# A change to a kernel

A Trainium2 kernel in raw Bass. Each change is traced through the code before it is run; then its result is given, and at the end why.

## The inputs

From the reference program:

~~~python
D_MODEL = 1024
BATCH = 1
SEQ = 1024
DEPTH = 2
N_META = 16
N_A_LAYERS = DEPTH // 2
N_B_LAYERS = DEPTH - N_A_LAYERS
POOL_WINDOWS = (2, 4, 8, 16)
N_POOL_GROUPS = len(POOL_WINDOWS)
POOL_GROUP_DIM = D_MODEL // N_POOL_GROUPS
HEAD_DIM = 64
N_Q_HEADS = D_MODEL // HEAD_DIM
N_KV_HEADS = max(1, N_Q_HEADS // 8)
GROUP = N_Q_HEADS // N_KV_HEADS
ATTN_DIM = N_Q_HEADS * HEAD_DIM
KV_DIM = N_KV_HEADS * HEAD_DIM
WINDOW = 128
BLOCK = 128
N_BUCKETS = 32
MAX_DISTANCE = 128
D_FF = (((8 * D_MODEL + 2) // 3 + 255) // 256) * 256
EPS = 1e-6
PAD_FRONT = (-N_META) % BLOCK
DEPTH_2 = 1
D_MIX = D_MODEL
D_A = D_MIX // 2
D_B = D_MIX - D_A
HEAD_A = 64
G_A = D_A // HEAD_A
HEAD_B = 64
H_B = D_B // HEAD_B
CHUNK = 128
DECAY_RANK = 64
ICLR_RANK = 64
LN_EPS = 1e-5
GN_EPS = 64e-5
ALPHA = (2 * DEPTH_2) ** 0.25
BETA = (8 * DEPTH_2) ** -0.25
N_COLS_A = 3 * D_A
N_COLS_B = 4 * D_B + DECAY_RANK + ICLR_RANK
N_COLS = N_COLS_A + N_COLS_B
_drawn_inputs = setup_inputs
def setup_inputs(seed=0):
    out = dict(first_inputs(seed))
    for name, value in second_inputs(seed + 1).items():
        if name != "x":
            out[name + "_2"] = value
    return out
def setup_inputs(seed=0):
    import zlib
    import numpy as np
    out = dict(_drawn_inputs(seed))
    spreads = {}
    factors = {'b_k': 24.984,
     'b_q': 3.522,
     'sinks': 8.0,
     'ln_v_g_2': 6.254,
     'ln_v_b_2': 28.554,
     'w_up_2': 4.854,
     'k_k_2': 25.876,
     'gn_g_2': 8.0,
     'gn_b_2': 42.921,
     'ln_b_2': 2.858,
     'b_spatial_2': 3.606}
    for name, (base, spread) in spreads.items():
        noise = np.random.default_rng([zlib.crc32(name.encode()), seed]).standard_normal(out[name].shape)
        drawn = base * np.exp(spread * noise) if base else spread * noise
        out[name] = __import__('jax').numpy.asarray(drawn.astype(out[name].dtype))
    for name, factor in factors.items():
        out[name] = (out[name] * factor).astype(out[name].dtype)
    return out
~~~

## The kernel

This version passes the check below. Parts that the changes do not touch are left out, as marked.

~~~python
import concourse.bass as bass
from concourse import mybir
from contextlib import ExitStack, contextmanager
from itertools import count, groupby
f32 = mybir.dt.float32
f32r = mybir.dt.float32r
ALU = mybir.AluOpType
ACT = mybir.ActivationFunctionType
P = 128
D = 1024
KC = D // P
SEQ = 1024
META = 16
NT = SEQ // P
TOK = META + SEQ
# ... lines 16 to 21 left out
HD = 64
PAD = P - META
# ... lines 24 to 33 left out
C_HOT = C_MPREV + 4 * META
# ... lines 35 to 39 left out
C_IND = C_CAUS + P
C_BACK = C_IND + 4 * 8
C_TRIX64 = C_BACK + 4 * P
# ... lines 43 to 51 left out
DA = 512
GA = DA // HD
COLS_A = 3 * DA
NB = 17
# ... lines 56 to 123 left out
class Builder:
    def __init__(self, nc, ctx, ins, out):
        self.nc, self.ctx, self.ins, self.out = nc, ctx, ins, out
        self.eps = self.sb(ctx, "eps", [P, 1])
        self.ident = self.sb(ctx, "identity", [P, P])
# ... lines 129 to 136 left out
        self.Y = self.sb(ctx, "Y", [P, NT + 1, D])
# ... lines 138 to 145 left out
    def sb(self, ctx, name, shape, dt=f32, side="left"):
        return ctx.enter_context(self.nc.sbuf_tensor(name, shape, dt, side=side))
    def ps(self, ctx, name, shape, dt=f32):
        return ctx.enter_context(self.nc.psum_tensor(name, shape, dt))
    def sem(self, ctx, name):
        handle = ctx.enter_context(self.nc.semaphore(name))
        self.scopes[-1].append(handle)
        return handle
    @contextmanager
    def stage(self, within=False):
        with ExitStack() as ctx:
            self.scopes.append([])
            yield ctx
            used = self.scopes.pop()
            if within:
                self.scopes[-1].extend(used)
            elif used:
                nums = sorted({handle.num for handle in used})
                runs = [list(run) for _, run in groupby(nums, key=lambda n, i=count(): n - next(i))]
                with self.nc.Block() as block:
                    @block.gpsimd
                    def _(pool):
                        for run in runs:
                            pool.sem_clear(range(run[0], run[-1] + 1))
    def alloc_x(self, ctx, name, tokens, side="left"):
# ... lines 171 to 173 left out
        self.XH = self.sb(ctx, name + "XH", [P, KC, tokens], f32r, side)
        self.XL = self.sb(ctx, name + "XL", [P, KC, tokens], f32r, side)
# ... lines 176 to 182 left out
def pool_stage(b, fetch, residual, store, post_gain, pre_gain, bias):
    nc, ins = b.nc, b.ins
# ... lines 185 to 188 left out
    with b.stage() as ctx:
        cst = b.sb(ctx, "pool_constants", [P, C_HOT])
# ... lines 191 to 196 left out
        scale = b.sb(ctx, "pool_scale_rows", [P, D])
# ... lines 198 to 206 left out
        tp = b.ps(ctx, "pool_tp", [P, KC, P])
# ... lines 208 to 214 left out
        def cols(t):
            return slice(TILES_META[t][0], TILES_META[t][0] + TILES_META[t][1])
        def placed(x, t):
            if t == 0:
                return x.rearrange("p k (i w) -> p k i w", i=2)[:, :, :, 0:META // 2]
            at = P * (t - 1) + (META // 2 if t <= 4 else META)
# ... lines 221 to 229 left out
        with nc.Block() as block:
# ... lines 231 to 263 left out
            def _(pool):
                pool.memset(b.eps[:, :], EPS).then_inc(s["eps"], 1)
                pool.wait_ge(s["eps"], 1)
                bias.gpsimd(pool)
                pool.wait_ge(s["bands"], 16)
                for t in range(N):
                    pool.wait_ge(s["rs"], t + 1)
                    if t >= 3:
                        pool.wait_ge(s["pt"], t - 1)
                    src = cst[0:rows(t), C_BAND:C_MBAND] if t else cst[0:META, C_MBAND:C_HOT]
                    pool.tensor_scalar(bs[0:rows(t), t % 3, 0:src.shape[1]], src, st[0:rows(t), 2, t:t + 1], None, ALU.mult).then_inc(s["bs"], 1)
# ... lines 275 to 312 left out
            def _(dve):
# ... lines 314 to 316 left out
                def low(t):
                    if 0 <= t < N:
                        dve.wait_ge(s["xh"], t + 1)
                        dve.tensor_tensor(placed(b.XL, t), gathered(turned(t), t), placed(b.XH, t).bitcast(f32), ALU.subtract).then_inc(s["xl"], 1)
# ... lines 321 to 422 left out
class Tail:
    STEPS = 5
    def __init__(self, b, ctx, name, tiles, residual, store, post_gain, pre_gain=None, modulate=None, cols=None,
                 ready=None, junk=None, tp=None, sole=False, loads=2, slots=2, lag_2=2, lag_h=3, lag_l=None):
# ... lines 427 to 430 left out
        self.cols = cols or (lambda t: slice(tiles[t][0], tiles[t][0] + tiles[t][1]))
# ... lines 432 to 438 left out
        self.scale = b.sb(ctx, name + "scale", [P, KC]) if modulate else None
# ... lines 440 to 442 left out
        self.tp = tp if tp is not None else b.ps(ctx, name + "tp", [P, slots, KC, P])
# ... lines 444 to 507 left out
        s, st, Y = self.s, self.st, self.b.Y
# ... lines 509 to 528 left out
    def scalar_high(self, act, t):
        s = self.s
        if 0 <= t < self.N:
# ... lines 532 to 536 left out
            for i, f in enumerate(self._halves(t)):
                act.wait_ge(s["tp"], t + i + 1)
                if self.modulate:
                    for k in range(f.start, f.stop):
# ... lines 541 to 544 left out
                        act.activation(self.xn[:, t % 2, P * k:P * (k + 1)], self.tp[:, t % self.slots, k, 0:r], ACT.Identity,
                                       bias=self.shift[:, k:k + 1], scale=self.scale[:, k:k + 1]).then_inc(s["xf"], 1)
# ... lines 547 to 564 left out
        s, st, Y = self.s, self.st, self.b.Y
# ... lines 566 to 587 left out
        s, st, Y, xn = self.s, self.st, self.b.Y, self.xn
# ... lines 589 to 636 left out
def strassen_ffn(b, fetch, name, layer, off, NS, make_tail, first_gain):
    nc, ins = b.nc, b.ins
# ... lines 639 to 650 left out
    with b.stage() as ctx:
        ps = b.ps(ctx, name + "ps", [P, 8, 512])
# ... lines 653 to 669 left out
        Y = b.Y[:, :, :].rearrange("p t d -> p (t d)")
# ... lines 671 to 673 left out
        raw, low, high = (rawE_plain[:, :, :], rawO), (lowE[:, :, :], lowO), (highE[:, :, :], highO)
# ... lines 675 to 678 left out
        def cache(j):
            x, at = (xh_flat, j) if j < in_h else (xl_flat, j - in_h)
# ... lines 681 to 694 left out
        tp = ps[:, bank_b[0]:bank_b[0] + 4].rearrange("p (s c) (f t) -> p s (c f) t", s=2, t=P)
# ... lines 696 to 802 left out
        with nc.Block() as block:
# ... lines 804 to 946 left out
            def _(pool):
                if off:
                    def gather(par, i, h_at, used):
                        pool.wait_ge(s["h"], h_at)
                        pool.wait_ge(s["meta"], used)
                        pool.tensor_copy(mt[:, par, META // 2 * i:META // 2 * (i + 1)], tm[:, par, 1 + i, 0, 0:META // 2]).then_inc(s["mt"], 1)
                    for q in range(2):
                        for i in range(2):
                            pool.wait_ge(s["h"], 2 * q + i + 1)
                            pool.tensor_copy(mt[:, q, META // 2 * i:META // 2 * (i + 1)], tm[:, 0, 1 + i, 0, 0:META // 2]).then_inc(s["mt"], 1)
                    def pair(m):
                        for par in range(2):
                            for i in range(2):
                                gather(par, i, 4 * m + 2 * par + i + 5, m + 2)
                    for m in range(N // 2):
                        pair(m)
# ... lines 963 to 1127 left out
            def _(dve):
# ... lines 1129 to 1163 left out
                    dve.tensor_tensor(sx[:, n, 1], sx_plain[:, n, 1], sx[:, n, 0].bitcast(f32), ALU.subtract).then_inc(s["sl"], 1)
# ... lines 1165 to 1182 left out
                def at(m, par):
# ... lines 1184 to 1252 left out
                    dve.tensor_tensor(quarter(b.XL, 0, 1), s2, quarter(b.XH, 0, 1).bitcast(f32), ALU.subtract).then_inc(s["sl"], 1)
# ... lines 1254 to 1351 left out
            def _(pe):
# ... lines 1353 to 1366 left out
                def meta_down(par, strip, first):
                    for x in range(2):
                        at = 32 * (strip + x)
# ... lines 1370 to 1453 left out
                def emptied(p, t):
                    if p == "P2" and off and t >= 2:
                        pe.wait_ge(s["c"], 3 * N)
                    if p == "P1":
                        pe.wait_ge(s["c"], 3 * N)
                        pe.wait_ge(s["g2"], N)
                        if off:
                            pe.wait_ge(s["mout"], 2)
                    if p in ("P5", "P3", "P7"):
                        pe.wait_ge(s["ev"], {"P5": 0, "P3": 4, "P7": 8}[p] + t + 1)
                    if p in ("P6", "P4"):
                        pe.wait_ge(s["acc"], {"P6": 0, "P4": 8}[p] + t + 1)
# ... lines 1466 to 1474 left out
                for n in range(LAST):
# ... lines 1476 to 1497 left out
                    if off and n == 7:
                        pe.wait_ge(s["strips"], 4)
                        for y in range(2):
                            if y:
                                pe.wait_ge(s["msum"], 2)
                            for x in range(2):
                                at = slice(32 * x + 64 * y, 32 * x + 64 * y + META)
# ... lines 1505 to 1529 left out
def project_features(b, fetch, name, chunks, small, evac_act, evac_dve=None, raws=3, guests=(), banks=4, within=False, ready_split=False):
    M = len(chunks)
    units = [(m, n, c0, w) for m in range(M) for n, (c0, w) in enumerate(chunks[m][1])]
# ... lines 1533 to 1535 left out
    for m, (_, _, gain) in enumerate(chunks):
# ... lines 1537 to 1561 left out
            def _(sp):
                for i in range(2, PIECES):
                    sp.dma_start(pieces[i], chunks[0][0][:, pair(i)]).then_inc(s_piece[i], 16)
                for dst, src in small:
                    sp.dma_start(dst, src).then_inc(s["small"], 16)
                for m in range(M):
                    if m >= raws:
                        sp.wait_ge(s["lo"], ready(m - raws))
                    if m:
                        sp.dma_start(raw[:, m % raws], chunks[m][0]).then_inc(s[f"r{m % raws}"], 16)
                    for guest in guests:
                        guest.sync(sp, m)
                fetch(sp)
                for guest in guests:
                    guest.sync(sp, M)
            @block.gpsimd
            def _(pool):
                for guest in guests:
                    guest.gpsimd(pool)
# ... lines 1581 to 1653 left out
            def _(pe):
                done = s["dve"] if evac_dve else s["act"]
                for m in range(M):
                    for guest in guests:
                        guest.tensor(pe, m)
                    if m:
                        pe.wait_ge(s["lo"], ready(m))
                    for us in ([of[0]] if m == 0 else [[u] for u in of[m]]):
                        for k in range(KC):
                            if m == 0 and k % 2 == 0 and k // 2 >= BEGIN:
                                pe.wait_ge(s["lo"], k // 2 - BEGIN + 1)
                            wh, wl = wH[:, m % 2, k], wL[:, m % 2, k]
                            if m == 0 and k // 2 < BEGIN:
                                wh, wl = (x[:, P * k:P * (k + 1)] for x in (b.first_high, b.first_low))
                            for u in us:
                                _, n, c0, w = units[u]
                                if u >= banks and k == 0:
                                    pe.wait_ge(done, u - banks + 1)
                                o = pr[:, u % banks, 0:w]
                                xh, xl = b.XH[:, k, c0:c0 + w], b.XL[:, k, c0:c0 + w]
                                pe.matmul(o, wh, xh, start=(k == 0), stop=False)
                                pe.matmul(o, wh, xl, start=False, stop=False)
                                last = pe.matmul(o, wl, xh, start=False, stop=(k == KC - 1))
                                if k == KC - 1:
                                    last.then_inc(s["unit"], 1)
                for guest in guests:
                    guest.tensor(pe, M)
# ... lines 1681 to 1697 left out
            def _(sp):
                for i in range(parts * NP):
                    c, k = i // NP, 2 * (i % NP)
                    if i >= raws:
                        sp.wait_ge(s["lo"], i - raws + 2 - BEGIN)
                    if i == 0:
                        sp.dma_start(lone[1], src[:, 1, 512 * order[0]:512 * (order[0] + 1)]).then_inc(s["k1"], 16)
                    else:
                        sp.dma_start(raw[:, i % raws], src[:, k:k + 2, 512 * order[c]:512 * (order[c] + 1)]).then_inc(s[f"r{i % raws}"], 16)
                    if i == 0:
                        for dst, a in small:
                            sp.dma_start(dst, a).then_inc(s["small"], 16)
                fetch(sp)
                if side:
                    side.sync(sp)
                if tail:
                    tail.load_gains(sp)
                    tail.sync(sp)
            @block.gpsimd
            def _(pool):
                if side:
                    side.gpsimd(pool)
                if tail:
                    tail.gpsimd(pool)
# ... lines 1722 to 1833 left out
class BiasTable:
    W = 3 * P
    COPIES = 16
    def __init__(self, b):
        self.b = b
        self.table = b.nc.dram_tensor("bias_table", [HEADS, P, self.W], f32, kind="Internal").ap()
# ... lines 1840 to 1847 left out
        ins = self.b.ins
# ... lines 1849 to 1868 left out
    def emptied(self, pe):
        pe.wait_ge(self.s_ge, 1)
# ... lines 1871 to 1889 left out
        Y = b.Y[:, :, :].rearrange("p t d -> p (t d)")
# ... lines 1891 to 1898 left out
        ins, s = self.b.ins, self.s
# ... lines 1900 to 1929 left out
            dve.scalar_tensor_tensor(self.acc, self.w[k % 2], self.cs[:, k:k + 1], self.acc, ALU.mult, ALU.add).then_inc(s["sum"], 1)
# ... lines 1931 to 1981 left out
def attention_stage(b, KT, V, QT, bias_rows, sinks):
# ... lines 1983 to 1985 left out
    with b.stage() as ctx:
# ... lines 1987 to 1992 left out
        tp = b.ps(ctx, "attn_tp", [P, 2, 4, P])
# ... lines 1994 to 2069 left out
            def _(pool):
                for u in range(U):
                    i = u % 4
                    pool.wait_ge(s["rd"], u + 1)
                    share = rden[:, i].rearrange("p (e o) -> p e o", o=1).broadcast_to([P, 2, 2 * P])
                    pool.tensor_tensor(pr[:, i, :, 0:2 * P], pr[:, i, :, 0:2 * P], share, ALU.mult).then_inc(s["pn"], 1)
            @block.scalar
            def _(act):
                for k in range(1, LAST):
                    if k < U + 1:
                        u = k - 1
                        i = u % 4
                        if u == 0:
                            act.wait_ge(s["less"], 2)
                        if u >= 4:
                            act.wait_ge(s["tp"], u - 3)
                            act.wait_ge(s["rd"], u - 3)
                        for e in range(2):
                            act.wait_ge(s["max"], 2 * u + e + 1)
                            act.activation(pr[:, i, e], lg[:, u % NP, e], ACT.Exp, bias=nm[:, i, e:e + 1], scale=-1.0, accum_out=den[:, i, e:e + 1]).then_inc(s["exp"], 1)
                    if 3 <= k < U + 3:
                        u = k - 3
                        act.wait_ge(s["tp"], u + 1)
                        if u >= 2:
                            act.wait_ge(s["pv"], u - 1)
                        act.activation(pT[:, u % 2], tp[:, u % 2], ACT.Copy).then_inc(s["pT"], 1)
                    if 4 <= k < U + 4:
                        u = k - 4
                        n, p, _ = unit(u)
                        act.wait_ge(s["pv"], u + 1)
                        act.activation(b.XH[:, p, P * n:P * (n + 1)], op[:, u % 2, 0:P], ACT.Copy).then_inc(s["xh"], 1)
def fetch_gate(b, sp, layer):
    b.fetch_first(sp, b.ins["w_gate_up"][layer][0][:, 0:4])
def layer1_mixer(b, residual_out, x1, ada_rows, bias_table):
    ins = b.ins
    with b.stage() as ctx:
# ... lines 2106 to 2110 left out
        with b.stage() as c2:
# ... lines 2112 to 2115 left out
            bv = b.sb(c2, "bv", [P, 1])
# ... lines 2117 to 2124 left out
            bias = BiasGuest(b, c2, bias_table.table, bias_rows, sinks)
            bias.end = len(chunks)
            ada = AdaGuest(b, c2, ada_rows, len(chunks) - 1)
            def evac(act, m, n, c0, w, bank, _, u):
                cols = slice(P + c0, P + c0 + w) if c0 < SEQ else slice(PAD, P)
# ... lines 2130 to 2157 left out
        self.sq = b.sb(ctx, "sq", [P, NT, DA])
        self.gv = b.sb(ctx, "gv", [P, DA])
        self.bv = b.sb(ctx, "bv_ln", [P, DA])
        self.ws = b.sb(ctx, "ws", [P, GA, P])
        self.bs = b.sb(ctx, "bs", [P, GA])
        self.eps = b.sb(ctx, "ln_eps", [P, 1])
# ... lines 2164 to 2167 left out
        ins, s_in = self.b.ins, self.s["in"]
# ... lines 2169 to 2176 left out
        pool.tensor_tensor(self.sq[:, :, :], self.V, self.V, ALU.mult).then_inc(s["sq"], 1)
# ... lines 2178 to 2233 left out
class GateGuest(Guest):
# ... lines 2235 to 2237 left out
        self.b, self.PB, self.out_a, self.bonus_out, self.gate_out = b, PB, out_a, bonus_out, gate_out
        self.a = b.Y[:, 0:4]
        self.lw = b.Y[:, 4:8].rearrange("p a (t f) -> p (a t) f", f=DA)
        self.low = PB[:, 16]
        self.up, self.w0 = PB[:, 15, 0:DA], PB[:, 15, DA:2 * DA]
        self.part = PB[:, 8]
        self.sq = (PB[:, 9], PB[:, 10])
        self.sd = PB[:, 11, 0:256]
        self.rn = (PB[:, 11, 256:512], PB[:, 11, 512:768])
        self.staged = (PB[:, 16], b.Y[:, NT])
        self.cols = b.sb(ctx, "gate_cols", [P, 5, 4])
        self.blk = b.sb(ctx, "blk", [P, P])
        self.ind = b.sb(ctx, "kk_ind", [P, 32])
        self.back = b.sb(ctx, "kk_back", [P, P])
        self.eps = b.sb(ctx, "kk_eps", [P, 1])
# ... lines 2253 to 2273 left out
        ins, s = self.b.ins, self.s
# ... lines 2275 to 2298 left out
    def gpsimd(self, pool):
        pool.memset(self.eps[:, :], 1e-12).then_inc(self.s["eps"], 1)
    def scalar_step(self, act, m):
        s, gp, cols = self.s, self.gp, self.cols
        if m == 1:
            act.wait_ge(self.units["dve"], 2)
            act.activation(self.low[0:HD], self.low[0:HD], ACT.Tanh).then_inc(s["th"], 1)
        if 2 <= m < 6:
# ... lines 2307 to 2310 left out
            for h in range(2):
                act.activation(self.a[:, c, 512 * h:512 * (h + 1)], gp[:, 2 * h + 1], ACT.Sigmoid, bias=cols[:, 0, c:c + 1]).then_inc(s["rate"], 1)
# ... lines 2313 to 2315 left out
        if 4 <= m < 8:
            c = m - 4
            act.wait_ge(s["eps"], 1)
            act.wait_ge(s["ind"], c + 1)
            if c:
                act.wait_ge(s["rn"], c)
            act.activation(self.sd, gp[:, 4, 0:256], ACT.Sqrt, bias=self.eps[:, :]).then_inc(s["sd"], 1)
        if 3 <= m < 7:
# ... lines 2324 to 2327 left out
            act.wait_ge(self.units["dve"], 2 * (1 + c) + 2)
            act.activation(self.PB[:, 12 + c], self.PB[:, 4 + c], ACT.Copy, scale=cols[:, 1, c:c + 1]).then_inc(s["raw"], 1)
            if c >= 2:
                act.wait_ge(s["ind"], c - 1)
            act.wait_ge(s["raw"], c + 1)
            act.activation(self.sq[c % 2], self.PB[:, 12 + c], ACT.Square).then_inc(s["sq"], 1)
        if 14 <= m < 17:
            c = m - 14
            act.wait_ge(self.units["dve"], 2 * (13 + c) + 2)
            act.activation(self.staged[c % 2], self.staged[c % 2], ACT.Silu).then_inc(s["silu"], 1)
        if m == NB:
            for h in range(2):
                act.wait_ge(self.units["dve"], 2 * (NB - 1) + h + 1)
                last = self.staged[1][:, 512 * h:512 * (h + 1)]
                act.activation(last, last, ACT.Silu).then_inc(s["silu"], 1)
    def vector(self, dve, m):
        s, gp, cols, PB = self.s, self.gp, self.cols, self.PB
        if m == 2:
            dve.wait_ge(s["in"], 176)
            dve.tensor_scalar(cols[:, 4], cols[:, 2], -1.0, 1.0, ALU.mult, ALU.add).then_inc(s["cols"], 1)
# ... lines 2348 to 2352 left out
        if 5 <= m < 9:
            c = m - 5
            dve.wait_ge(s["sd"], c + 1)
            if c >= 2:
                dve.wait_ge(s["back"], c - 1)
            dve.reciprocal(self.rn[c % 2], self.sd).then_inc(s["rn"], 1)
        if 3 <= m < 7:
            c = m - 3
            dve.wait_ge(s["cols"], 1)
# ... lines 2362 to 2364 left out
            dve.wait_ge(self.units["dve"], 2 * (1 + c) + 2)
            dve.scalar_tensor_tensor(self.part, self.a[:, c], cols[:, 2, c:c + 1], PB[:, 4 + c], ALU.mult, ALU.mult).then_inc(s["part"], 1)
            dve.wait_ge(s["raw"], c + 1)
            dve.wait_ge(s["part"], c + 1)
            dve.scalar_tensor_tensor(PB[:, 4 + c], PB[:, 4 + c], cols[:, 4, c:c + 1], self.part, ALU.mult, ALU.add).then_inc(s["key"], 1)
        if 6 <= m < 10:
            c = m - 6
            dve.wait_ge(s["back"], c + 1)
            dve.wait_ge(s["sq"], c + 1)
# ... lines 2374 to 2377 left out
        if 10 <= m < 14:
            c = m - 10
            dve.wait_ge(s["sum"], c + 1)
            dve.wait_ge(self.units["dve"], 2 * (9 + c) + 2)
            for h in range(2):
                x = slice(512 * h, 512 * (h + 1))
                dve.tensor_tensor(self.staged[c % 2][:, x], gp[:, 2 * (c % 2) + h], PB[:, 8 + c, x], ALU.mult).then_inc(s["bv"], 1)
        if 9 <= m < 13:
# ... lines 2386 to 2390 left out
            dve.wait_ge(self.units["dve"], 2 * (5 + c) + 2)
            dve.wait_ge(s["key"], c + 1)
            dve.scalar_tensor_tensor(self.staged[c % 2], PB[:, c], cols[:, 3, c:c + 1], PB[:, 4 + c], ALU.mult, ALU.mult).then_inc(s["rk"], 1)
    def tensor(self, pe, m):
# ... lines 2395 to 2407 left out
        if 4 <= m < 8:
            c = m - 4
            pe.wait_ge(s["sq"], c + 1)
            if c:
                pe.wait_ge(s["sd"], c)
            for j in range(4):
                mm = pe.matmul(gp[32 * j:32 * (j + 1), 4, 0:256], self.ind[:, :], self.sq[c % 2][:, 256 * j:256 * (j + 1)], start=True, stop=True)
            mm.then_inc(s["ind"], 1)
        if 6 <= m < 10:
# ... lines 2417 to 2426 left out
            mm.then_inc(s["back"], 1)
        if 10 <= m < 14:
# ... lines 2429 to 2431 left out
            if c >= 2:
                pe.wait_ge(s["bv"], 2 * (c - 1))
            for h in range(2):
                mm = pe.matmul(gp[:, 2 * (c % 2) + h], self.blk[:, :], self.staged[c % 2][:, 512 * h:512 * (h + 1)], start=True, stop=True)
            mm.then_inc(s["sum"], 1)
def recurrent_inputs(b, PB, tris, out_a, bonus_out, gate_out):
    ins = b.ins
    with b.stage() as ctx:
# ... lines 2440 to 2443 left out
        s_zero, s_diff = b.sem(ctx, "shift_zero"), b.sem(ctx, "shift_diff")
        gates = GateGuest(b, ctx, PB, tris, out_a, bonus_out, gate_out)
        order = gates.ORDER
        started = []
        def evac_act(act, m, n, c0, w, bank, s_dve, u):
            if not started:
                started.append(1)
                act.activation(shifted[:, :, 0:1], mu[:, 0:2].rearrange("p (a o) -> p a o", o=1), ACT.Copy, scale=0.0).then_inc(s_zero, 1)
# ... lines 2452 to 2454 left out
        def evac_dve(dve, m, n, c0, w, bank, s_dve, u):
# ... lines 2456 to 2460 left out
            dve.tensor_tensor(diff[u % 2][:, 0:w], before, now, ALU.subtract).then_inc(s_diff, 1)
# ... lines 2462 to 2466 left out
class Marks:
    def __init__(self, sem, names):
        self.sem, self.names, self.n = sem, names, 0
    def mark(self, ins, name):
        assert self.names[self.n % len(self.names)] == name, (self.names[self.n % len(self.names)], name)
        self.n += 1
        ins.then_inc(self.sem, 1)
    def wait(self, eng, t, name):
        if t >= 0:
            eng.wait_ge(self.sem, t * len(self.names) + self.names.index(name) + 1)
def recurrence_stage(b, PB, kk, ab, lw, tris, later):
    nc, ins = b.nc, b.ins
    H = CHUNK
    LV = 6
    HL = 2 * (LV - 1)
    r, k, v = (PB[:, 4 * i:4 * i + 4] for i in range(3))
    with b.stage() as ctx:
        cst = b.sb(ctx, "masks", [P, 3 + LV, 2, H])
# ... lines 2485 to 2499 left out
        S = b.sb(ctx, "S", [P, 4, H])
# ... lines 2501 to 2506 left out
        s_in, s_c, s_cen, s_later = (b.sem(ctx, "rec_" + n) for n in ("in", "const", "center", "later"))
        def marks(name, names):
            return Marks(b.sem(ctx, "rec_" + name), names)
        halves = range(HL)
        pa = marks("pe_pre", ["cum", "ab", "ab1", "ak", "tx", "tab", "tkv"])
        pp = marks("pe_p", [f"p{h}" for h in halves])
# ... lines 2513 to 2528 left out
        def at(e, q):
# ... lines 2530 to 2552 left out
        with nc.Block() as block:
            @block.sync
            def _(sp):
                src = ins["cst"][:, C_TRIX64:C_END].rearrange("p (l t) -> p l t", t=H)
                for i in range(2):
                    sp.dma_start(cst[:, :, i], src).then_inc(s_in, 16)
                for dst, kept in later:
                    sp.dma_start(dst, kept).then_inc(s_later, 16)
                b.fetch_first(sp, ins["w_out_2"][0:P, 0:512])
                sp.wait_ge(s_later, 16 * len(later))
            @block.gpsimd
            def _(pool):
                pool.memset(S[:, :, :], 0.0).then_inc(s_c, 1)
                pool.wait_ge(s_in, 32)
                pool.tensor_scalar(center[:, :], cst[:, 1, 0], -1.0 / HD, None, ALU.add).then_inc(s_cen, 1)
                def other(t, l):
                    da.wait(pool, t, "lt1")
                    if l >= 3:
                        pp.wait(pool, t, f"p{2 * (l - 3) + 1}")
                    else:
                        pp.wait(pool, t - 1, f"p{2 * (l + LV - 4) + 1}")
                    po.mark(pool.tensor_tensor(Uo[:, slot(t, l)], LT[:, t % 2], wide(lvl[l]), ALU.mult), f"u{l}")
                def start(t):
                    da.wait(pool, t, "xm")
                    pi.mark(pool.tensor_tensor(turned(t), turned(t), wide(eye), ALU.add), "eye")
                    other(t, 1)
                start(0)
                for t in range(NT):
                    for l in range(2, LV):
                        other(t, l)
                    if t + 1 < NT:
                        start(t + 1)
            @block.scalar
            def _(act):
# ... lines 2587 to 2607 left out
                def middle(t, h):
                    g = h % 2
                    pp.wait(act, t, f"p{h}")
# ... lines 2611 to 2754 left out
            def _(pe):
# ... lines 2756 to 2800 left out
                def turn(t, pair, n):
                    aa.wait(pe, t, "xi" if n == "tab" else "tab")
                    da.wait(pe, t, "kt")
                    for c in range(4):
                        for i, src in enumerate(pair):
                            for q in range(2):
                                for e in range(2):
                                    mm = pe.matmul(wk[at(e, q), e, 4 * H * i + H * c:4 * H * i + H * (c + 1)], src[rows(e), c, chunk(t, q)], center[rows(e), :] if src is v else b.ident[rows(e), rows(e)], start=True, stop=True)
                    pa.mark(mm, n)
# ... lines 2810 to 2847 left out
                def closed(t):
# ... lines 2849 to 2855 left out
                    for c in range(4):
                        for q in range(2):
                            for e in range(2):
                                mm = pe.matmul(wk[rows(e), q, H * c:H * (c + 1)], T[at(e, q), t % 3, 0, head(e, c)], XT(t, e, c, q), start=True, stop=True)
# ... lines 2860 to 2862 left out
                    for c in range(4):
                        for q in range(2):
                            for e in range(2):
                                mm = pe.matmul(ch[at(e, q), head(e, c)], XT(t, e, c, q), MV[at(e, q), head(e, c)], start=True, stop=True)
                    pw.mark(mm, "uu")
                def chain(t, n):
# ... lines 2869 to 2880 left out
                    elif n in ("sa0", "sa1"):
# ... lines 2882 to 2886 left out
                        for c in range(4):
                            for e in range(2):
                                mm = pe.matmul(ch[at(e, q), head(e, c)], WT[rows(e), q, c], S[rows(e), c], start=True, stop=True)
                    elif n in ("st0", "st1"):
                        dd.wait(pe, t, f"sa{q}1")
                        for c in range(4):
                            for i, right in ((2, T[:, t % 3, 3]), (1, SA)):
                                for e in range(2):
                                    mm = pe.matmul(ch[rows(e), H * c:H * (c + 1)], T[at(e, q), t % 3, i, head(e, c)], right[at(e, q), head(e, c)], start=(i == 2), stop=(i == 1))
                    else:
                        da.wait(pe, t, "rk")
                        dd.wait(pe, t, "sx1" if q else "sa01")
                        for c in range(4):
                            for i, left in ((0, SA), (1, T[:, t % 3, 3])):
                                for e in range(2):
                                    mm = pe.matmul(yp[rows(e), P * c + H * q:P * c + H * (q + 1)], left[at(e, q), head(e, c)], RBK[at(e, q), t % 3, i, head(e, c)],
# ... lines 2903 to 2911 left out
                turn(0, (kk, ab), "tab")
                pe.wait_ge(s_cen, 1)
                turn(0, (k, v), "tkv")
                steps = {1: ("ys0",), 3: ("sa0",), 4: ("st0",), 5: ("sa1", "ys1"), 6: ("y0",), 7: ("st1",), 8: ("y1",)}
                for t in range(NT + 1):
                    more = t + 1 < NT
                    for h in halves:
# ... lines 2919 to 2925 left out
                        if more:
# ... lines 2927 to 2933 left out
                                inverse_start(t + 1)
                            if h == 8:
                                turn(t + 1, (kk, ab), "tab")
                            if h == 9:
                                turn(t + 1, (k, v), "tkv")
                        if h == 5 and t < NT:
                            values(t)
                        if t < NT:
                            product(t, h)
                        if h:
                            if t < NT:
                                update(t, h - 1)
                        elif t:
                            update(t - 1, HL - 1)
# ... lines 2948 to 2975 stand in the diff
                sp.dma_start(*joined).then_inc(s["joined"], 16)
                sp.wait_ge(s["joined"], 16)
            @block.gpsimd
            def _(pool):
                pool.memset(eps[:, :], 64e-5).then_inc(s["eps"], 1)
                for i in range(8):
                    c, t = sl(i)
                    pool.wait_ge(s["aff"], i + 1)
# ... lines 2984 to 3066 stand in the diff
    XS = 3
    def __init__(self, b, ctx, x, out, ready):
        self.b, self.x, self.out, self.ready = b, x, out, ready
        self.rx = b.sb(ctx, "fin_x", [P, self.XS, 512])
        self.z = b.sb(ctx, "fin_z", [P, 2, D])
        self.g = b.sb(ctx, "fin_g", [P, D])
        self.be = b.sb(ctx, "fin_b", [P, D])
        self.eps = b.sb(ctx, "fin_eps", [P, 1])
        self.st = b.sb(ctx, "fin_st", [P, NT, 2, 6])
        self.mv = b.sb(ctx, "fin_mv", [P, NT, 2])
        self.sd = b.sb(ctx, "fin_sd", [P, 3, NT])
        self.s = {n: b.sem(ctx, "fin_" + n) for n in ("x0", "x1", "x2", "gb", "eps", "z", "st", "mv", "sd", "rs", "shift", "c", "n", "o", "out")}
        self.pieces = [(t, slice(0, D)) for t in range(NT - 1)] + [(NT - 1, slice(512 * h, 512 * (h + 1))) for h in range(2)]
    def load_gains(self, sp):
        sp.dma_start(self.g[:, :], rows_of(self.b.ins["ln_g_2"])).then_inc(self.s["gb"], 16)
        sp.dma_start(self.be[:, :], rows_of(self.b.ins["ln_b_2"])).then_inc(self.s["gb"], 16)
    def sync(self, sp):
        s, N = self.s, len(self.pieces)
        for u in range(2 * NT + 5):
# ... lines 3086 to 3091 left out
            if i >= 0:
                t, cols = self.pieces[i]
                sp.wait_ge(s["o"], i + 1)
                sp.dma_start(self.out[0, P * t:P * (t + 1), cols], self.b.Y[:, t, cols]).then_inc(s["out"], 16)
        sp.wait_ge(s["out"], 16 * N)
    def gpsimd(self, pool):
        pool.memset(self.eps[:, :], 1e-5).then_inc(self.s["eps"], 1)
    def scalar(self, act, k):
        s = self.s
        if k == 0:
            act.wait_ge(s["eps"], 1)
        if k < NT:
            act.wait_ge(s["mv"], k + 1)
            act.activation(self.sd[:, 0, k:k + 1], self.mv[:, k, 1:2], ACT.Sqrt, bias=self.eps[:, :]).then_inc(s["sd"], 1)
# ... lines 3106 to 3108 left out
            for t, cols in self.pieces:
                if t == k:
                    act.activation(self.z[:, t % 2, cols], self.b.Y[:, t, cols], ACT.Identity, bias=self.sd[:, 2, t:t + 1], scale=self.sd[:, 1, t:t + 1]).then_inc(s["c"], 1)
# ... lines 3112 to 3118 left out
    def vector(self, dve, k):
        s, z, sd = self.s, self.z, self.sd
# ... lines 3121 to 3125 left out
        for i, (t, cols) in enumerate(self.pieces):
            if t == k - 1:
                dve.wait_ge(s["c"], i + 1)
                dve.tensor_tensor(z[:, t % 2, cols], z[:, t % 2, cols], self.g[:, cols], ALU.mult).then_inc(s["n"], 1)
                dve.wait_ge(s["n"], i + 1)
                dve.tensor_tensor(self.b.Y[:, t, cols], z[:, t % 2, cols], self.be[:, cols], ALU.add).then_inc(s["o"], 1)
        if k < NT:
            dve.wait_ge(s["sd"], k + 1)
            dve.reciprocal(sd[:, 1, k:k + 1], sd[:, 0, k:k + 1]).then_inc(s["rs"], 1)
            dve.wait_ge(s["rs"], k + 1)
            dve.scalar_tensor_tensor(sd[:, 2, k:k + 1], self.mv[:, k, 0:1], -1.0, sd[:, 1, k:k + 1], ALU.mult, ALU.mult).then_inc(s["shift"], 1)
    def tensor(self, pe, t):
        pass
def second_block(b, x4, ada_rows, right, early):
    nc, ins = b.nc, b.ins
    gate = ada_rows[0, 2 * D:3 * D]
    out_a = nc.dram_tensor("out_a", [P, NT, DA], f32, kind="Internal").ap()
    gmlp_stage(b)
    early.close()
    left = ExitStack()
    PB = b.sb(left, "PB", [P, NB, SEQ])
    bonus_out = nc.dram_tensor("bonus", [P, 4, SEQ], f32, kind="Internal").ap()
    gate_out = nc.dram_tensor("gates", [P, 3, SEQ], f32, kind="Internal").ap()
    tris = b.sb(left, "tris", [P, 2, CHUNK])
    recurrent_inputs(b, PB, tris, out_a, bonus_out, gate_out)
    right.close()
    with ExitStack() as ctx:
        bv = b.sb(ctx, "bonus_in", [P, 4, SEQ])
# ... lines 3154 to 3165 stand in the diff
                       lambda dve, c, t, bank: dve.tensor_tensor(b.Y[:, t, 512 * c:512 * (c + 1)], bank, gate_rows[:, 512 * c:512 * (c + 1)], ALU.mult),
                       make_tail=lambda ctx, ready: FinalTail(b, ctx, x4, b.out, ready))
def program(nc, ins, out):
    with ExitStack() as ctx:
        b = Builder(nc, ctx, ins, out)
        b.s_first = b.sem(ctx.enter_context(b.stage()), "first_weights")
        meta, x = ins["meta_tokens"], ins["x"]
        with ExitStack() as first, ExitStack() as early:
            b.alloc_x(first, "b1", TOK, "right")
            b.first_high = b.sb(early, "first_high", [P, 512], f32r)
            bias_table = BiasTable(b)
            pool_stage(b, lambda sp: fetch_gate(b, sp, 0), lambda t: meta if t == 0 else x[0, P * (t - 1):P * t, :], b.res[0], ins["norm_mix_post"][0], ins["norm_ffn_pre"][0], bias_table)
            def fetch_keys(sp):
                b.fetch_first(sp, ins["w_k"].rearrange("(k p) f -> p k f", p=P)[:, 0:4])
                sp.dma_start(b.gains_kv[:, :], ins["gains_kv"]).then_inc(b.s_first, 16)
                b.fetched += 1
            def gain_keys(dve):
                w = b.first[:, :].rearrange("p (k f) -> p k f", f=P)
                g = b.gains_kv[:, 0:4].rearrange("p (k o) -> p k o", o=1).broadcast_to([P, 4, P])
                return dve.tensor_tensor(w, w, g, ALU.mult)
            strassen_ffn(b, fetch_keys, "f0", 0, META, 2, lambda ctx, ready, tp: Tail(
                b, ctx, "p1", TILES_META, lambda t: b.res[0][TILES_META[t][0]:TILES_META[t][0] + TILES_META[t][1], :], b.res[1], ins["norm_ffn_post"][0], sole=True, loads=3,
                cols=lambda t: slice(P * (t - 1), P * t) if t else slice(SEQ, TOK), ready=ready, tp=tp), gain_keys)
            ada_rows = nc.dram_tensor("ada_rows", [1, 3 * D], f32, kind="Internal").ap()
# ... lines 3190 to 3192 left out
            strassen_ffn(b, lambda sp: b.fetch_first(sp, ins["w_in_2"][0:P, 512:1024]), "f1", 1, 0, 1, lambda ctx, ready, tp: Tail(
                b, ctx, "p3", TILES_SEQ, lambda t: x3[P * t:P * (t + 1), :], x4, ins["norm_ffn_post"][1], modulate=(scale1, shift), sole=True, loads=4, ready=ready, tp=tp, junk=b.Y[:, NT]), None)
            second_block(b, x4, ada_rows, first, early)
def kernel(**inputs):
# ... lines 3197 to 3200 left out
    ins = {n[3:]: nc.dram_tensor(n, a.shape, mybir.dt.from_np(a.dtype), kind="ExternalInput").ap() for n, a in arrays.items()}
    out = nc.dram_tensor("out", (1, SEQ, D), f32, kind="ExternalOutput").ap()
# ... lines 3203 to 3205 left out
~~~

## The check

Each version is built for the chip and then run in the instruction-level simulator with its race detector on. The run must end, and the outputs must be finite and agree with the reference within bounds. A version can fail by a data race, a semaphore race, a deadlock, NaN or inf, wrong values, a read of memory that it has not written, or a refusal by the build. The simulator fills memory that was never written with NaN and refuses most reads of bytes that still belong to an earlier tile.

## Change 1, to the kernel above

~~~diff
--- before.py
+++ after.py
@@ -2948,28 +2948,25 @@
 def recurrent_output(b, PB, bv, later, joined, gates):
     nc, ins = b.nc, b.ins
     y, gated = PB[:, 0:4], PB[:, 12:16]
+    sq = PB[:, 4:8].rearrange("p c (i t) -> p (c i) t", t=512)
+    a = joined[0]
+    TH = NT // 2
     with b.stage() as ctx:
         ind = b.sb(ctx, "gn_ind", [P, 4, 8])
-        back = b.sb(ctx, "gn_back", [8, 4, P])
         eps = b.sb(ctx, "gn_eps", [P, 1])
         cols = b.sb(ctx, "gn_cols", [P, 2, 4])
-        sq = b.sb(ctx, "gn_sq", [P, 8, 512])
-        sd = b.sb(ctx, "gn_sd", [8, 2, 2, 512])
+        sd = b.sb(ctx, "gn_sd", [P, 2, TH * 8])
+        rs = b.sb(ctx, "gn_rs", [P, 2, TH * 8])
+        pv = b.ps(ctx, "gn_var", [P, 2, 512])
         pp = b.ps(ctx, "gn_ps", [P, 4, 512])
-        s = {n: b.sem(ctx, "gn_" + n) for n in ("in", "eps", "mm", "dve", "act", "sq", "rs", "aff", "sum", "out", "gates", "joined")}
-        units = [("var", i) for i in range(2)] + [("back", i) for i in range(8)]
-        def emptied(eng, u):
-            if units[u][0] == "var":
-                eng.wait_ge(s["act"], units[u][1] + 1)
-            else:
-                eng.wait_ge(s["dve"], units[u][1] + 1)
+        tp = b.ps(ctx, "join_tp", [P, 2, 4, P])
+        s = {n: b.sem(ctx, "gn_" + n) for n in ("in", "eps", "var", "sq", "sd", "rs", "back", "norm", "aff", "sum", "out", "gh", "gl", "gates", "joined", "tp", "h", "l")}
         def sl(i):
             return i % 4, slice(512 * (i // 4), 512 * (i // 4 + 1))
         with nc.Block() as block:
             @block.sync
             def _(sp):
                 sp.dma_start(ind[:, :, :], ins["cst"][:, C_IND:C_BACK].rearrange("p (f h) -> p f h", h=8)).then_inc(s["in"], 16)
-                sp.dma_start(back[:, :, :], ins["cst"][0:8, C_BACK:C_TRIX64].rearrange("h (f p) -> h f p", p=P)).then_inc(s["in"], 16)
                 sp.dma_start(cols[:, 0], ins["gn_g_2"]).then_inc(s["in"], 16)
                 sp.dma_start(cols[:, 1], ins["gn_b_2"]).then_inc(s["in"], 16)
                 sp.dma_start(*later).then_inc(s["gates"], 16)
@@ -2984,83 +2981,116 @@
                     pool.tensor_tensor(y[:, c, t], y[:, c, t], bv[:, c, t], ALU.add).then_inc(s["sum"], 1)
             @block.tensor
             def _(pe):
-                pe.wait_ge(s["in"], 64)
-                for u, (what, i) in enumerate(units):
-                    if u >= 4:
-                        emptied(pe, u - 4)
-                    if what == "var":
+                def variance(h):
+                    for t in range(TH):
                         for c in range(4):
-                            pe.wait_ge(s["sq"], 4 * i + c + 1)
-                            mm = pe.matmul(pp[0:8, u % 4], ind[:, c], sq[:, 4 * i + c], start=(c == 0), stop=(c == 3))
-                    else:
-                        pe.wait_ge(s["rs"], i // 4 + 1)
-                        mm = pe.matmul(pp[:, u % 4], back[:, i % 4], sd[:, i // 4, 1], start=True, stop=True)
-                    mm.then_inc(s["mm"], 1)
+                            if t == 0:
+                                pe.wait_ge(s["sq"], 4 * h + c + 1)
+                            mm = pe.matmul(pv[:, h, 8 * t:8 * (t + 1)], sq[:, 4 * h + c, P * t:P * (t + 1)], ind[:, c], start=(c == 0), stop=(c == 3))
+                    mm.then_inc(s["var"], 1)
+                def back(h):
+                    pe.wait_ge(s["rs"], h + 1)
+                    for c in range(4):
+                        if h:
+                            pe.wait_ge(s["norm"], c + 1)
+                        for t in range(TH):
+                            for e in range(2):
+                                at = 8 * t + 2 * c + e
+                                mm = pe.matmul(pp[HD * e:HD * (e + 1), c, P * t:P * (t + 1)], rs[:, h, at:at + 1].broadcast_to([P, HD]), b.ident[:, :], start=True, stop=True)
+                        mm.then_inc(s["back"], 1)
+                def turn(t):
+                    if t == 0:
+                        pe.wait_ge(s["joined"], 16)
+                    if t >= 2:
+                        pe.wait_ge(s["l"], t - 1)
+                    for c in range(4):
+                        mm = pe.transpose(tp[:, t % 2, c], a[:, t, P * c:P * (c + 1)], b.ident[:, :])
+                    mm.then_inc(s["tp"], 1)
+                pe.wait_ge(s["in"], 48)
+                variance(0)
+                variance(1)
+                back(0)
+                for t in range(3):
+                    turn(t)
+                back(1)
+                for t in range(3, NT):
+                    turn(t)
             @block.scalar
             def _(act):
+                def affine(i):
+                    c, t = sl(i)
+                    act.wait_ge(s["norm"], i + 1)
+                    act.activation(y[:, c, t], y[:, c, t], ACT.Identity, bias=cols[:, 1, c:c + 1], scale=cols[:, 0, c:c + 1]).then_inc(s["aff"], 1)
+                def high(i):
+                    c, t = sl(i)
+                    act.wait_ge(s["out"], i + 1)
+                    act.activation(b.XH[:, 4 + c, t], gated[:, c, t], ACT.Copy).then_inc(s["gh"], 1)
+                def join(t):
+                    act.wait_ge(s["tp"], t + 1)
+                    act.activation(b.XH[:, 0:4, P * t:P * (t + 1)], tp[:, t % 2], ACT.Copy).then_inc(s["h"], 1)
                 act.wait_ge(s["eps"], 1)
                 for i in range(8):
                     c, t = sl(i)
                     act.activation(sq[:, i], y[:, c, t], ACT.Square).then_inc(s["sq"], 1)
-                for i in range(2):
-                    act.wait_ge(s["mm"], i + 1)
-                    act.activation(sd[:, i, 0], pp[0:8, i], ACT.Sqrt, bias=eps[0:8, :], scale=1.0 / HD).then_inc(s["act"], 1)
-                act.wait_ge(s["in"], 64)
-                for i in range(8):
-                    c, t = sl(i)
-                    act.wait_ge(s["dve"], i + 1)
-                    act.activation(y[:, c, t], y[:, c, t], ACT.Identity, bias=cols[:, 1, c:c + 1], scale=cols[:, 0, c:c + 1]).then_inc(s["aff"], 1)
+                for h in range(2):
+                    act.wait_ge(s["var"], h + 1)
+                    act.activation(sd[:, h], pv[:, h, 0:8 * TH], ACT.Sqrt, bias=eps[:, :], scale=1.0 / HD).then_inc(s["sd"], 1)
+                act.wait_ge(s["in"], 48)
+                for i in range(4):
+                    affine(i)
+                for t in range(2):
+                    join(t)
+                for i in range(4, 8):
+                    affine(i)
+                    high(i - 4)
+                    join(i - 2)
+                for i in range(4, 8):
+                    if i < 6:
+                        join(i + 2)
+                    high(i)
             @block.vector
             def _(dve):
-                for i in range(8 + 4):
-                    if i < 8:
-                        c, t = sl(i)
-                        u = 2 + i
-                        if i % 4 == 0:
-                            h = i // 4
-                            dve.wait_ge(s["act"], h + 1)
-                            dve.reciprocal(sd[:, h, 1], sd[:, h, 0]).then_inc(s["rs"], 1)
-                        dve.wait_ge(s["mm"], u + 1)
-                        dve.wait_ge(s["sq"], i + 1)
-                        dve.tensor_tensor(y[:, c, t], y[:, c, t], pp[:, u % 4], ALU.mult).then_inc(s["dve"], 1)
-                    if i >= 4:
-                        c, t = sl(i - 4)
-                        dve.wait_ge(s["sum"], i - 3)
-                        dve.wait_ge(s["gates"], 16)
-                        dve.tensor_tensor(gated[:, c, t], gates[c][:, t], y[:, c, t], ALU.mult).then_inc(s["out"], 1)
-def join_stage(b, PB, a):
-    nc = b.nc
-    gate = PB[:, 12:16]
-    with b.stage() as ctx:
-        tp = b.ps(ctx, "join_tp", [P, 2, 4, P])
-        s_tp, s_h, s_l, s_gh, s_gl = (b.sem(ctx, "join_" + n) for n in ("tp", "h", "l", "gh", "gl"))
-        with nc.Block() as block:
-            @block.tensor
-            def _(pe):
-                for t in range(NT):
-                    if t >= 2:
-                        pe.wait_ge(s_l, t - 1)
-                    for c in range(4):
-                        mm = pe.transpose(tp[:, t % 2, c], a[:, t, P * c:P * (c + 1)], b.ident[:, :])
-                    mm.then_inc(s_tp, 1)
-            @block.scalar
-            def _(act):
-                for t in range(NT):
-                    if t % 2 == 0:
-                        c = t // 2
-                        act.activation(b.XH[:, 4 + c], gate[:, c], ACT.Copy).then_inc(s_gh, 1)
-                    act.wait_ge(s_tp, t + 1)
-                    act.activation(b.XH[:, 0:4, P * t:P * (t + 1)], tp[:, t % 2], ACT.Copy).then_inc(s_h, 1)
-            @block.vector
-            def _(dve):
-                for t in range(NT):
-                    if t % 2 == 0:
-                        c = t // 2
-                        dve.wait_ge(s_gh, c + 1)
-                        dve.tensor_tensor(b.XL[:, 4 + c], gate[:, c], b.XH[:, 4 + c].bitcast(f32), ALU.subtract).then_inc(s_gl, 1)
-                    dve.wait_ge(s_h, t + 1)
+                def inverse(h):
+                    dve.wait_ge(s["sd"], h + 1)
+                    dve.reciprocal(rs[:, h], sd[:, h]).then_inc(s["rs"], 1)
+                def norm(i):
+                    c, t = sl(i)
+                    dve.wait_ge(s["back"], i + 1)
+                    dve.wait_ge(s["sq"], i + 1)
+                    dve.tensor_tensor(y[:, c, t], y[:, c, t], pp[:, c], ALU.mult).then_inc(s["norm"], 1)
+                def gate(i):
+                    c, t = sl(i)
+                    dve.wait_ge(s["sum"], i + 1)
+                    dve.wait_ge(s["gates"], 16)
+                    dve.tensor_tensor(gated[:, c, t], gates[c][:, t], y[:, c, t], ALU.mult).then_inc(s["out"], 1)
+                def low(i):
+                    c, t = sl(i)
+                    dve.wait_ge(s["gh"], i + 1)
+                    dve.tensor_tensor(b.XL[:, 4 + c, t], gated[:, c, t], b.XH[:, 4 + c, t].bitcast(f32), ALU.subtract).then_inc(s["gl"], 1)
+                def join(t):
+                    dve.wait_ge(s["h"], t + 1)
                     o = (slice(None), slice(0, 4), slice(P * t, P * (t + 1)))
-                    dve.tensor_tensor(b.XL[o], tp[:, t % 2], b.XH[o].bitcast(f32), ALU.subtract).then_inc(s_l, 1)
+                    dve.tensor_tensor(b.XL[o], tp[:, t % 2], b.XH[o].bitcast(f32), ALU.subtract).then_inc(s["l"], 1)
+                inverse(0)
+                inverse(1)
+                for i in range(4):
+                    norm(i)
+                for t in range(2):
+                    join(t)
+                for i in range(4, 8):
+                    norm(i)
+                    gate(i - 4)
+                    join(i - 2)
+                    if i > 4:
+                        low(i - 5)
+                low(3)
+                for i in range(4, 8):
+                    if i < 6:
+                        join(i + 2)
+                    gate(i)
+                    if i > 4:
+                        low(i - 1)
+                low(7)
 class FinalTail:
     STEPS = 1
     ALPHA = 2 ** 0.25
@@ -3154,12 +3184,12 @@
         kk, ab = PB[:, 12:16], b.Y[:, 0:4]
         lw = b.Y[:, 4:8].rearrange("p a (t f) -> p (a t) f", f=DA)
         recurrence_stage(b, PB, kk, ab, lw, tris, [(bv[:, :, :], bonus_out)])
-        gates = b.sb(ctx, "gates_in", [P, 3, SEQ])
+        gates = PB[:, 8:11]
         a = b.Y[:, 0:4].rearrange("p a (t f) -> p (a t) f", f=DA)
-        recurrent_output(b, PB, bv, (gates[:, :, :], gate_out), (a, out_a), [gates[:, c] for c in range(3)] + [b.Y[:, NT]])
-    with ExitStack() as right:
+        right = ExitStack()
         b.alloc_x(right, "b3", SEQ, "right")
-        join_stage(b, PB, a)
+        recurrent_output(b, PB, bv, (gates, gate_out), (a, out_a), [gates[:, c] for c in range(3)] + [b.Y[:, NT]])
+    with right:
         left.close()
         gate_rows = b.Y[:, NT]
         project_tokens(b, lambda sp: None, "w_out_", ins["w_out_2"], 2, [(gate_rows, rows_of(gate))],
~~~

### Trace

1. Hunks in order.
- Hunk 1: `sq` becomes a view of `PB[:, 4:8]`; `back` and its DMA go; `sd`, `rs` are [128, 2, 32]; PSUM gains `pv` and `tp` beside `pp`; semaphores are renamed and the join's are added.
- Hunk 2: PE gets `variance`, `back`, `turn`; ACT gets `affine`, `high`, `join`; DVE gets `inverse`, `norm`, `gate`, `low`, `join`; `join_stage` is removed.
- Hunk 3: `gates` moves to `PB[:, 8:11]`; `b3` XH/XL is allocated before `recurrent_output`.

2. Counts and space. Three DMAs increment `in` (`ind`, `cols[:, 0]`, `cols[:, 1]`): 48, matching both `wait_ge(s["in"], 48)`. PSUM: `pv` 2 banks, `pp` 4, `tp` 2×4×128×4 B = 2 banks; 8 of 8, one bank per `tp` slot. SBUF: XH and XL (32 KiB each) now live beside PB 68 KiB, Y 36 KiB, `bv` 16 KiB: 184 KiB, with `gates_in` (12 KiB) and `gn_sq` (16 KiB) removed. Other residents are left out, so no total can be formed.

3. Aliases. `r, k, v` are `PB[:, 0:4]`, `[4:8]`, `[8:12]`, read in `recurrence_stage`, an earlier block. `sq` overwrites k and the gates DMA overwrites v only in this block. The rearrange gives eight slots [128, 512]; `sq[:, i]` is written and `sq[:, 4h + c]` read under the same index, matching `sl(i)` = (i % 4, half i // 4). `y` = 0:4, `sq` = 4:8, `gates` = 8:11, `gated` = 12:16 are disjoint. `a` is `Y[:, 0:4]`, the fourth gate `Y[:, NT]`.

4. `variance(h)`: lhsT `sq` [128 features, 128 tokens], rhs `ind[:, c]` [128, 8], output `pv[:, h, 8t:8t+8]`, tokens on partitions. Can a later `start` spoil an earlier group in the bank? Loop t is outside c, so each group of four closes before the next `start`; the Trainium skill, "PSUM — Partial Sum Buffer", states that the first-matmul flag clears bits, not data, and that matmuls complete in program order. Columns 0..31 are written; the Sqrt reads `0:8 * TH` = 0..31 of bank h after `var` ≥ h+1, while PE writes the other bank. Waits `sq` ≥ 1..4, then 5..8, cover the squares.

5. `back(h)`: lhsT is `rs[:, h, at]` broadcast to [128, 64], rhs `ident`, so out[m, n] = rs[token n, at]. `at = 8t + 2c + e` picks tile t, head 2c+e, which belongs on partitions 64e..64e+63 of chunk c; the output is `pp[64e:64e+64, c, 128t:128(t+1)]`. Both e use all 128 rows, so these are column tiles on disjoint partitions. Is a step-0 stationary operand legal? Dim 0 still steps one row and the later dim is an element step within the partition; on step 0 for this operand the Trainium skill does not say. `back(1)` rewrites bank c after `norm` ≥ c+1, the read by `norm(c)`. `norm(i)` waits `back` ≥ i+1 (1..4, then 5..8), and `sq` ≥ i+1 protects the Square's read of `y`.

6. `y` chain per i: `norm` → `affine` (`norm` ≥ i+1) → pool add (`aff` ≥ i+1) → `gate` (`sum` ≥ i+1, `gates` ≥ 16) → `high` (`out` ≥ i+1) → `low` (`gh` ≥ i+1). Each function is issued in ascending i: gate 0..3 then 4..7, high 0..3 then 4..7, low 0,1,2,3,4,5,6,7 (i−5 for 5..7, `low(3)`, i−1 for 5..7, `low(7)`). Counts therefore name unique instructions. `bv` landed under `s_later` in the previous stage.

7. `tp` ring: `turn(t)` waits `joined` ≥ 16 at t = 0, and `l` ≥ t−1 for t ≥ 2, meaning DVE `join(t−2)` finished; that waited `h` ≥ t−1, so ACT's read also finished. ACT and DVE never read one slot together, since DVE `join(t)` follows `h` ≥ t+1. Join order on both engines: 0, 1, then i−2 = 2..5, then 6, 7. XH rows 0:4 (joins) and 4:8 (`high`) are disjoint and together cover all of XH and XL.

8. Is there a cycle? PE order: V0, V1, B0, T0, T1, T2, B1, T3..T7.
- ACT squares, V0/V1, Sqrts, inverses, B0, `norm` 0..3, `affine` 0..3 run in a line.
- T0, T1 need only the DMA. ACT `join` 0, 1, then DVE `join` 0, 1 give `l` = 2. T2 needs `l` ≥ 1; B1 needs `norm` 1..4. Both met.
- i = 4: DVE `norm(4)` (`back` ≥ 5), `gate(0)` (`sum` ≥ 1), `join(2)` needs `h` ≥ 3. ACT `affine(4)`, `high(0)` (`out` ≥ 1), `join(2)` (`tp` ≥ 3). DVE issues `norm(4)` and `gate(0)` before it blocks on `h`, so ACT proceeds.
- i = 5: T3 needs `l` ≥ 2, met. DVE `norm(5)`, `gate(1)`; ACT `affine(5)`, `high(1)`, `join(3)`; DVE `join(3)`, `low(0)`.
- i = 7: T5 needs `l` ≥ 4 from i = 5. After `high(3)`, `low(2)` and `low(3)` (`gh` ≥ 4) are met.
- Last loop: T6 needs `l` ≥ 5, T7 `l` ≥ 6, both given. ACT `join(6)`, DVE `join(6)`, `gate(4)` (`sum` ≥ 5), ACT `high(4)`, `join(7)`; DVE `join(7)`, `gate(5)`, `low(4)`; `gate(6)`, `high(6)`, `gate(7)`, `high(7)`, `low(7)` at `gh` ≥ 8. Every wait is reached.

9. Same-engine neighbours. DVE: `rs` is read only by PE under `rs` ≥ h+1. `low(i)` reads `gated` written by `gate(i)` on DVE; the chain `out` → `high` → `gh` orders it. ACT: `affine(i)` rewrites `y` read by its own Square; ordered through `norm`, which waited `sq`. The Sqrt's `eps` is behind `eps` ≥ 1. All DVE SBUF inputs start at partition 0, with at most one PSUM input.

10. Removed boundaries. The block end between the two old stages ordered `gated` and `a`; `out` and `joined` replace it. The later DMA into `gate_rows = Y[:, NT]` is in `project_tokens`, a later block. XH/XL on the right side reuse bytes freed by `right.close()` and are written before any read. `b3` is on the right side while `bv` and PB free on the left; the allocator's lines are left out.

11. Weighing. No printed line shows a race, cycle, bad index or unwritten read. The riskiest new accesses are `turn(t)` rewriting `tp[:, t % 2]`, closed by `pe.wait_ge(s["l"], t - 1)`, and `back(1)` rewriting `pp`, closed by `pe.wait_ge(s["norm"], c + 1)`. What stays open is a build refusal, for the broadcast stationary operand or for SBUF space. The forecast is a pass.

Verdict before the run: it passes the check (chance of passing: 77 in 100).

### Result

The version passed the check.

## Why change 1 passed

A near version failed with a data race:

~~~text
PsumBankConflict: PSUM bank conflict (core 0): Activation READ(gn_var) and the earlier PE WRITE(gn_var) both use PSUM bank 0, partitions 0-31, and nothing orders them: the earlier instruction is PE instruction #15162 and engine Activation is only synchronized with PE instructions through #15153.
Prior Instruction I-22491 :  PE Matmult out=[dt.float32@gn_var_set+48:[[512, 128], [1, 8]]] in=[dt.float32@gn_ind_set:[[32, 128], [1, 8]], dt.float32@PB_set+6400:[[17408, 128], [1, 128]]] start_tensor_calc=True stop_tensor_calc=False tile_size=(128, 128) tile_position=(0, 0) 
[cut]
~~~

From that version to this one:

~~~diff
--- before.py
+++ after.py
@@ -2958,5 +2958,5 @@
         sd = b.sb(ctx, "gn_sd", [P, 2, TH * 8])
         rs = b.sb(ctx, "gn_rs", [P, 2, TH * 8])
-        pv = b.ps(ctx, "gn_var", [P, 512])
+        pv = b.ps(ctx, "gn_var", [P, 2, 512])
         pp = b.ps(ctx, "gn_ps", [P, 4, 512])
         tp = b.ps(ctx, "join_tp", [P, 2, 4, P])
@@ -2987,6 +2987,5 @@
                             if t == 0:
                                 pe.wait_ge(s["sq"], 4 * h + c + 1)
-                            at = 8 * (TH * h + t)
-                            mm = pe.matmul(pv[:, at:at + 8], sq[:, 4 * h + c, P * t:P * (t + 1)], ind[:, c], start=(c == 0), stop=(c == 3))
+                            mm = pe.matmul(pv[:, h, 8 * t:8 * (t + 1)], sq[:, 4 * h + c, P * t:P * (t + 1)], ind[:, c], start=(c == 0), stop=(c == 3))
                     mm.then_inc(s["var"], 1)
                 def back(h):
@@ -3036,5 +3035,5 @@
                 for h in range(2):
                     act.wait_ge(s["var"], h + 1)
-                    act.activation(sd[:, h], pv[:, 8 * TH * h:8 * TH * (h + 1)], ACT.Sqrt, bias=eps[:, :], scale=1.0 / HD).then_inc(s["sd"], 1)
+                    act.activation(sd[:, h], pv[:, h, 0:8 * TH], ACT.Sqrt, bias=eps[:, :], scale=1.0 / HD).then_inc(s["sd"], 1)
                 act.wait_ge(s["in"], 48)
                 for i in range(4):
~~~

The weakest place is `pv`. The Sqrt for half 0 waits only for `act.wait_ge(s["var"], h + 1)`, and PE goes straight on to `variance(1)` with no wait on `sd`, so the read and those writes can overlap. The shape `[P, 2, 512]` with `pv[:, h, ...]` puts each half in its own 2 KiB bank. The rule comes from the Trainium skill, "PSUM — Partial Sum Buffer": two engines on one bank × quadrant collide even at disjoint columns, so guarding goes by bank, not by address. The message agrees.

In the near version `pv` was `[P, 512]`, one bank, with `at = 8 * (TH * h + t)`. I-22491 writes `gn_var_set+48`, and 48 = 8 × (4 + 2): h = 1, t = 2. Its `start_tensor_calc=True` means c = 0. `PB_set+6400` = 6 × 1024 + 256 is `sq[:, 4]` at t = 2. It is the ninth matmul of `variance(1)`, and #15162 − #15153 = 9, so ACT was synchronized only through the end of `variance(0)`. The reader is likely the h = 0 Sqrt on columns 0..31. The waits are identical in both versions; only the bank split protects the passing one. Behaviour on a chip: not run.

The trace in hindsight. Step 4 decided it: the Sqrt reads "bank h after `var` ≥ h+1, while PE writes the other bank". Step 11 left `pv` out of its riskiest accesses, though the near version broke there. The pass settles both open doubts for the build and simulator: the broadcast stationary `rs` operand was accepted, and SBUF space sufficed. On a chip, that operand is not run. Step 5's head order `2c+e` rested on the unprinted contents of `ind`; steps 2 and 10 rested on left-out residents and allocator lines.

To carry over. When a change packs several matmul results into one PSUM tensor and another engine reads one part while PE writes the next, work out the bank and quadrant of each part. Disjoint columns of one bank × quadrant need separate banks or quadrants, or a wait that covers the whole overlap.
